# A change to a kernel

A Trainium2 kernel in raw Bass. Each change is traced through the code before it is run; then its result is given, and at the end why.

## The inputs

From the reference program:

~~~python
D_MODEL = 1024
BATCH = 1
SEQ = 256
DEPTH = 2
DEC_BATCH = 8
DEC_SEQ = 4
PAST_LEN = 2048
PAGE_SIZE = 128
N_MIXERS = 2
N_SSM_LAYERS = (DEPTH + 1) // 2
N_NSA_LAYERS = DEPTH // 2
MIX_WIDTH = D_MODEL
N_MEM = 256
MEM_HEADS = 4
MEM_HEAD_DIM = 64
MEM_WIDTH = MEM_HEADS * MEM_HEAD_DIM
SSM_WIDTH = MIX_WIDTH - MEM_WIDTH
SSM_GROUP = 16
SSM_GROUPS = SSM_WIDTH // SSM_GROUP
SSM_STATE = 64
DT_MIN = 1e-3
DT_MAX = 1e-1
NSA_HEAD_DIM = 64
NSA_HEADS = (MIX_WIDTH - MEM_WIDTH) // NSA_HEAD_DIM
NSA_KV_HEADS = 3
NSA_GROUP = NSA_HEADS // NSA_KV_HEADS
NSA_WIDTH = NSA_HEADS * NSA_HEAD_DIM
NSA_KV_WIDTH = NSA_KV_HEADS * 2 * NSA_HEAD_DIM
CMP_BLOCK = 32
CMP_STRIDE = 16
CMP_HIDDEN = 2 * NSA_HEAD_DIM
SEL_BLOCK = 64
SEL_TOP = 16
WINDOW = 512
SLC_Q_BLOCK = 32
WIN_Q_BLOCK = 128
SSM_IN = SSM_WIDTH + MEM_WIDTH
NSA_IN = NSA_WIDTH + 3 * NSA_KV_WIDTH + 3 * NSA_HEADS + MEM_WIDTH
D_FF = -(-8 * D_MODEL // (3 * 256)) * 256
RMS_EPS = 1e-6
NEG = -1e30
BIG = 1e30
~~~

The reference program's inputs, by name, type and shape:

~~~text
x_prompt: float32 [1, 256, 1024]
x_sample: float32 [8, 4, 1024]
mem_prompt: float32 [1, 256, 1024]
state_ssm_re: float32 [1, 8, 48, 64]
state_ssm_im: float32 [1, 8, 48, 64]
cache_cmp_kv: float32 [1, 160, 128, 3, 2, 64]
cache_slc_kv: float32 [1, 160, 128, 3, 2, 64]
cache_win_kv: float32 [1, 8, 512, 3, 2, 64]
cache_mem_kv: float32 [2, 8, 256, 4, 2, 64]
page_table: int32 [8, 16]
norm_mix_pre: float32 [2, 1024]
norm_mix_post: float32 [2, 1024]
norm_ffn_pre: float32 [2, 1024]
norm_ffn_post: float32 [2, 1024]
w_out: float32 [2, 1024, 1024]
w_mem_kv: float32 [2, 1024, 512]
w_ffn_in: float32 [2, 1024, 5632]
w_ffn_out: float32 [2, 2816, 1024]
ssm_w_in: float32 [1, 1024, 1024]
ssm_a_re: float32 [1, 48, 64]
ssm_a_im: float32 [1, 48, 64]
ssm_log_dt: float32 [1, 48]
ssm_b_re: float32 [1, 48, 64, 16]
ssm_b_im: float32 [1, 48, 64, 16]
ssm_c_re: float32 [1, 48, 16, 64]
ssm_c_im: float32 [1, 48, 16, 64]
ssm_d: float32 [1, 768]
ssm_w_glu: float32 [1, 768, 768]
ssm_b_glu: float32 [1, 768]
nsa_w_in: float32 [1, 1024, 2212]
nsa_cmp_pe: float32 [1, 32, 2, 64]
nsa_cmp_w1: float32 [1, 32, 2, 64, 128]
nsa_cmp_b1: float32 [1, 2, 128]
nsa_cmp_w2: float32 [1, 2, 128, 64]
~~~

## The kernel

This version passes the check below. Parts that the changes do not touch are left out, as marked.

~~~python
from contextlib import ExitStack
import concourse.bass as bass
from concourse import mybir
import numpy as np
F32 = mybir.dt.float32
I32 = mybir.dt.int32
ALU = mybir.AluOpType
ACT = mybir.ActivationFunctionType
AX_X = mybir.AxisListType.X
SP, POOL = mybir.EngineType.SP, mybir.EngineType.Pool
P = 128
D = 1024
KC = D // P
TP = 256
B = 8
TS = 4
T = TP + B * TS
FF = 2816
FC = FF // P
# ... lines 20 to 22 left out
SEG = 64
NSEG = TP // SEG
OCT = 8
NO = SC // OCT
H = 3
G = 4
PAGE = 128
NPG = 16
PG_STEP = 4
PAST = NPG * PAGE
NCMP = PAST // 16 - 1
NCP = TP // 16 - 1
WIN = 512
# ... lines 36 to 41 stand in the diff
SEQ_TAB = 2 * np.pi
N_MEM_SLAB, N_IN_SLAB, N_GLU_SLAB, N_OUT_SLAB, N_NSA_SLAB = 2, 4, 3, 4, 9
FI, FO = FC, 2 * KC
C1 = {"ident": (0, 128), "ones": (128, 256), "tau": (256, 320), "halfpi": (320, 321), "eps": (321, 322)}
C1N = 322
_c2 = [("causal", 384), ("cmask_d", 30), ("cmask_m", 30), ("cmp_d", NCMP), ("win_d", WIN), ("new_d", 32),
       ("slope", 3), ("gsel", 4), ("same", 128), ("earlier", 33 * 33), ("spread", 128)]
C2, _at = {}, 0
# ... lines 50 to 60 left out
class Banks:
# ... lines 62 to 69 left out
        trips, per, full0, free0 = self.loop
# ... lines 71 to 75 left out
    def fill(self, pe, key, b, i=None):
        per = self.loop[1][b] if self.loop else 0
        before = self.n_free[b]
        if self.loop:
            pe.wait_ge(self.free[b], i * per + before)
        elif before:
            pe.wait_ge(self.free[b], before)
        self.n_full[b] += 1
        self.n_free[b] += 1
        self.uses[key] = (b, self.n_full[b], per, before)
    def filled(self, ins, key):
        ins.then_inc(self.full[self.uses[key][0]], 1)
    def _value(self, v, per, i):
        return v if not per or i is None else i * per + v
    def take(self, eng, key, i=None):
        b, v, per, _ = self.uses[key]
        eng.wait_ge(self.full[b], self._value(v, per, i))
    def give(self, ins, key):
        ins.then_inc(self.free[self.uses[key][0]], 1)
    def wait_given(self, eng, key, i=None):
        b, _, per, before = self.uses[key]
        eng.wait_ge(self.free[b], self._value(before + 1, per, i))
    def wait_former(self, eng, key, i=None):
        b, _, per, before = self.uses[key]
# ... lines 100 to 109 left out
        i, per, n0 = self.lp
# ... lines 111 to 113 left out
    def tick(self, ins):
        ins.then_inc(self.sem, 1)
        self.n += 1
# ... lines 117 to 121 left out
    def step(self, ins):
        self.tick(ins)
        self.sync()
def trunk_kernel(nc, x_in, mem_in, cst1_in, cst2_in, slcd_in, prm_in, bmat_in, cmat_in, w8_in, wglu_in, wfi_in, wfo_in,
# ... lines 126 to 128 left out
    with ctx:
# ... lines 130 to 136 left out
        M_ = sb("mixed", KC * T)
        HID = sb("hidden", FC * T)
        W_ = sb("slabs", SLOTS * SLAB)
        AR = sb("arena", 12288)
        KV = sb("cmp_kv", 4 * H * NCMP + B * H * 64)
        U = sb("phase", 8704)
# ... lines 143 to 149 left out
        X = X_[:, :].rearrange("p (k t) -> p k t", t=T)
        Hn = Hn_[:, :].rearrange("p (k t) -> p k t", t=T)
        Z = Z_[:, :].rearrange("p (k t) -> p k t", t=T)
        M = M_[:, :].rearrange("p (k t) -> p k t", t=T)
        HD = HID[:, :].rearrange("p (k t) -> p k t", t=T)
# ... lines 155 to 158 left out
        def c2(name):
            a, b = C2[name]
            return XT[:, a:b]
# ... lines 162 to 164 left out
        ident, ones = c1("ident"), c1("ones")
# ... lines 166 to 171 left out
        QMB = AR[:, 9728:10752].rearrange("p (c b r) -> p c b r", c=2, b=B)
        MP = [AR[:, 10752 + 512 * j:11264 + 512 * j].rearrange("p (t n) -> p t n", t=2) for j in range(2)]
        MPT = AR[:, 11776:12288]
        PG = [AR[:, 6144 * s:6144 * s + 6144].rearrange("p (g c h s) -> p g c h s", g=NPG, c=16, h=H) for s in range(2)]
        BT = [HID[:, 3072 * r:3072 * r + 3072].rearrange("p (c n) -> p c n", n=P) for r in range(2)]
        R0 = Z_[:, 8 * T:8 * T + SC * SEG]
        R0S = Z_[:, 8 * T + SC * SEG:8 * T + SC * SEG + SC * B * TS]
        BX = [KV[:, 768 * r:768 * r + 768].rearrange("p (c j) -> p c j", j=32) for r in range(3)]
        BIN = [XT[:, 768 * r:768 * r + 768].rearrange("p (c j) -> p c j", j=32) for r in range(2)]
        W1S = U[:, 0:4096].rearrange("p (c a j f) -> p c a j f", c=2, a=2, j=8)
        COS = U[:, 4096:5632].rearrange("p (c t) -> p c t", t=SEG)
        SIN = U[:, 5632:7168].rearrange("p (c t) -> p c t", t=SEG)
        CM = [U[:, 7168 + 768 * r:7936 + 768 * r].rearrange("p (c j) -> p c j", j=32) for r in range(2)]
# ... lines 185 to 188 left out
        KCT = KV[:, 0:4 * H * NCMP].rearrange("p (b n) -> p b n", b=4)
        VC = KV[:, 4 * H * NCMP:].rearrange("p (b n) -> p b n", b=B)
        HCMP = [sb("cmp_hidden", H * NCMP)[:, :], XT[:, 2048:2048 + H * NCMP]]
        W1P = U[:, 0:4096].rearrange("p (a j f) -> p a j f", a=2, j=16)
        PTC = HID[:, 0:3072].rearrange("p (g q) -> p g q", q=TP)
        SU = [HID[:, 3072 + 768 * r:3840 + 768 * r].rearrange("p (g n) -> p g n", g=2) for r in range(2)]
        KD = HID[:, 4608:6144].rearrange("p (j n) -> p j n", n=TP)
# ... lines 196 to 201 left out
        MISC = HCMP[0]
        GP = MISC[:, 0:72].rearrange("p (t n) -> p t n", t=2)
        GS = MISC[:, 72:108]
        GR = MISC[:, 108:117]
        CMX, CSM = MISC[:, 120:144], MISC[:, 144:168]
        NM, RS, RW = [STAT[:, 80:84], STAT[:, 84:88]], [STAT[:, 88:92], STAT[:, 92:96]], MISC[:, 168:172]
        IMP = MISC[:, 180:279].rearrange("p (h j) -> p h j", h=H)
        MS = MISC[:, 279:378].rearrange("p (h j) -> p h j", h=H)
        NS, SS = STAT[:, 60:69], STAT[:, 69:78]
        QBD = U[:, 8288:8672].rearrange("p (b h r) -> p b h r", b=4, h=H)
        Q0 = Hn_[:, 384:768].rearrange("p (h r) -> p h r", h=H)
        VN = Hn_[:, 768:1152].rearrange("p (j e) -> p j e", e=64)
        PC = Hn_[:, 1152:1536].rearrange("p (h n) -> p h n", h=H)
        PTN = Hn_[:, 1536:1920]
        PCT = Hn_[:, 1920:2304]
        GT = HID[:, 6200:6236].rearrange("p (n g) -> p n g", g=G)
# ... lines 218 to 224 stand in the diff
        WK = AR[:, 0:6144].rearrange("p (b h n) -> p b h n", b=4, h=H)
        WV = AR[:, 6144:12288].rearrange("p (b t n) -> p b t n", b=B, t=4)
        KP = [AR[:, 6144 * s:6144 * s + 6144].rearrange("p (g h n) -> p g h n", g=NPG, h=H) for s in range(2)]
        VP = [AR[:, 3072 * s:3072 * s + 3072].rearrange("p (g n) -> p g n", g=NPG) for s in range(4)]
        BK = [ctx.enter_context(nc.psum_tensor(f"bank{b}", [P, 512], F32)) for b in range(8)]
        banks = Banks([sem(f"bank{b}_full") for b in range(8)], [sem(f"bank{b}_free") for b in range(8)])
        x_loaded, cst_loaded, prm_loaded, smat_loaded = sem("x_loaded"), sem("cst_loaded"), sem("prm_loaded"), sem("smat_loaded")
        memt_loaded, mkv_loaded, w1_loaded = sem("memt_loaded"), sem("mkv_loaded"), sem("w1_loaded")
# ... lines 233 to 251 left out
        kpage_loaded = [[sem(f"key_pages{s}_{c}_loaded") for c in range(2)] for s in range(2)]
        vpage_loaded = [sem(f"value_pages{s}_loaded") for s in range(4)]
        win_used = sem("window_values_used")
        kv_stored, kd_done, kept = sem("kv_stored"), sem("prompt_keys_copied"), sem("slc_values_used")
# ... lines 256 to 262 left out
        def page_numbers(eng, which, b, i, pool_in):
            at = PT[0:1, bass.ds(i * PG_STEP + b * NPG, PG_STEP)]
            return nc.values_load_multi_w_load_instructions(at, engines=[which], min_val=0, max_val=pool_in.shape[0] - 1)[1]
        def page(pool_in, r):
            return pool_in[bass.ds(r, 1), :, :].rearrange("a p n -> p (a n)")
        def load_key_pages(eng, which, b, s):
            with eng.Fori(0, NPG // PG_STEP) as i:
                for u, r in enumerate(page_numbers(eng, which, b, i, slck_in)):
                    lo = 64 * (b % 2)
                    dst = AR[lo:lo + 64, bass.ds(i * (384 * PG_STEP) + (6144 * s + 384 * u), 384)]
                    eng.dma_start(dst, page(slck_in, r)).then_inc(kpage_loaded[s][b % 2], 16)
        def load_value_pages(eng, which, b, s):
            with eng.Fori(0, NPG // PG_STEP) as i:
                for u, r in enumerate(page_numbers(eng, which, b, i, slcv_in)):
                    dst = AR[:, bass.ds(i * (192 * PG_STEP) + (3072 * s + 192 * u), 192)]
                    eng.dma_start(dst, page(slcv_in, r)).then_inc(vpage_loaded[s], 16)
        def wait_value_slot(eng, b):
# ... lines 280 to 284 left out
            else:
                eng.wait_ge(kept, b - 3)
# ... lines 287 to 290 left out
        def release(n, key=None, half=None):
            if key is not None:
                b, v, per, _ = banks.uses[key]
# ... lines 294 to 296 left out
        FIRST = {}
# ... lines 298 to 318 left out
        def _(pe):
# ... lines 320 to 355 left out
            def mem_project(l):
# ... lines 357 to 375 left out
                for c in range(2):
                    for t in range(2):
                        ins = nc.tensor.transpose(BK[b][:, 256 * c + P * t:256 * c + P * t + P],
                                                  MKV[:, t, 256 * c:256 * c + P], ident)
# ... lines 380 to 476 left out
            def compress(u, c, i):
                key = ("hc", u, c)
                banks.fill(pe, key, 5 + c, i)
                if c == 0:
                    pe.wait_ge(page_loaded[u], i * (16 * NPG) + 16 * NPG)
# ... lines 482 to 501 left out
            def channel_mixer(l):
# ... lines 503 to 528 left out
                banks.wait_given(pe, ("fi", l, "last", 1))
# ... lines 530 to 589 left out
            gemm("out", 0, M, KC, N_OUT_SLAB, KC, post=post(1), ready=lambda k: pe.wait_ge(mix_done, k + 1) if k < 6 else None)
# ... lines 591 to 594 left out
            def gates(wt):
# ... lines 596 to 598 left out
                for j, (t0, n) in enumerate(((0, P), (P, P), (TP, B * TS))):
# ... lines 600 to 614 left out
            banks.filled(nc.tensor.matmul(BK[4][:, 0:36], c2("spread")[0:32, :], GS[0:32, :], start=True, stop=True), "rowgates")
# ... lines 616 to 626 left out
            for b3 in range(3):
                key = ("vt", b3)
                banks.fill(pe, key, b3)
                for jj in range(2):
                    for t in range(2):
                        ins = nc.tensor.transpose(BK[b3][:, P * (2 * t + jj):P * (2 * t + jj) + P],
                                                  Z[:, 9 + 2 * b3 + jj, t * P:t * P + P], ident)
# ... lines 634 to 646 left out
            for par in range(2):
                key = ("pcs", par)
                banks.fill(pe, key, 5 + par)
                r = 64 * par
                for t in range(2):
                    for h in range(H):
                        for gg in range(2):
                            n = (t * H + h) * 2 + gg
                            ins = nc.tensor.matmul(BK[5 + par][:, NCP * n:NCP * n + NCP], Z[r:r + 64, 2 * h + gg, t * P:t * P + P],
# ... lines 656 to 658 left out
            for n in range(6):
                key = ("pct", n)
                banks.fill(pe, key, 5 + n % 2)
                for g in range(2):
                    for t in range(2):
                        ins = nc.tensor.transpose(BK[5 + n % 2][0:NCP, 256 * g + P * t:256 * g + P * t + P],
                                                  SCP[:, t, 2 * n + g, :], ident)
# ... lines 666 to 672 left out
            def unit_scores(n):
                h, par, br = n // 4, n // 2 % 2, n % 2
                r = 64 * par
                keys = Z[0:64, 9 + 3 * br + h, 0:TP] if par == 0 else KD[64:128, 3 * br + h, :]
                for gg in range(2):
# ... lines 678 to 681 left out
                    banks.filled(nc.tensor.matmul(BK[b][:, P:P + TP], Z[r:r + 64, 2 * h + gg, P:TP], keys, start=True, stop=True), key)
            def unit_turn(n):
                pe.wait_ge(u_prob, n + 1)
                for gg in range(2):
                    key = ("ut", n, gg)
                    banks.fill(pe, key, 4 + gg)
                    for j in range(3):
                        ins = nc.tensor.transpose(BK[4 + gg][:, P * j:P * j + P], SU[n % 2][:, gg, P * j:P * j + P], ident)
                    banks.filled(ins, key)
            def unit_pv(n):
                h, par, br = n // 4, n // 2 % 2, n % 2
                r = 64 * par
                if n % 4 == 0:
                    banks.fill(pe, ("po", h), 6)
                if br == 0:
                    for gg in range(2):
                        nc.tensor.matmul(BK[6][r:r + 64, TP * gg:TP * gg + TP], VCP[0:NCP, 64 * h:64 * h + 64],
                                         PTC[0:NCP, 4 * h + par + 2 * gg, :], start=(gg == 0), stop=False, skip_group_check=True)
                for gg in range(2):
                    banks.wait_given(pe, ("ut", n, gg))
                    nc.tensor.matmul(BK[6][r:r + 64, TP * gg:TP * gg + TP], VT[:, 0, 3 * br + h, :], PTU[n % 2][:, gg, 0:TP],
                                     start=False, stop=False, skip_group_check=True)
                    ins = nc.tensor.matmul(BK[6][r:r + 64, TP * gg + P:TP * gg + TP], VT[:, 1, 3 * br + h, :],
                                           PTU[n % 2][:, gg, TP:TP + P], start=False, stop=(br == 1), skip_group_check=True)
# ... lines 706 to 731 left out
            for j3 in range(2):
                key = ("vn", j3)
                banks.fill(pe, key, 4 + j3)
                for j in range(3):
                    ins = nc.tensor.transpose(BK[4 + j3][0:32, P * j:P * j + P], Z[:, 9 + 3 * j3 + j, TP:T], ident)
# ... lines 737 to 739 left out
            for j in range(6):
                ins = nc.tensor.matmul(BK[0][:, 32 * j:32 * j + 32], Q0[0:64, j % 3, :], Z[0:64, 9 + j, TP:T], start=True, stop=True)
            banks.filled(ins, "snew")
            banks.fill(pe, "scs", 1)
            for b in range(4):
                for h in range(H):
                    ins = nc.tensor.matmul(BK[1][32 * b:32 * b + 32, P * h:P * h + NCMP], QBD[:, b, h, :],
                                           KCT[:, b, NCMP * h:NCMP * h + NCMP], start=True, stop=True)
# ... lines 748 to 750 left out
                key = ("sws", h)
                banks.fill(pe, key, (2, 3, 4)[h])
                for b in range(4):
                    ins = nc.tensor.matmul(BK[(2, 3, 4)[h]][32 * b:32 * b + 32, :], QBD[:, b, h, :], WK[:, b, h, :],
                                           start=True, stop=True)
                banks.filled(ins, key)
            pe.wait_ge(imp_done, 1)
# ... lines 758 to 766 stand in the diff
                key = ("swt", t)
                banks.fill(pe, key, t % 4)
                for h in range(H):
                    if t < 4:
                        ins = nc.tensor.transpose(BK[t % 4][:, P * h:P * h + P], SW[:, h, P * t:P * t + P], ident)
                    else:
                        ins = nc.tensor.transpose(BK[t % 4][0:32, P * h:P * h + P], SW[:, h, WIN:WIN + 32], ident)
# ... lines 774 to 801 stand in the diff
                banks.fill(pe, key, g % 4)
                for h in range(H):
                    if g == 0:
                        pe.wait_ge(ss_prob, h + 1)
                    ins = nc.tensor.transpose(BK[g % 4][:, P * h:P * h + P], S_SLC[:, h, P * g:P * g + P], ident)
                banks.filled(ins, key)
            banks.fill(pe, ("st", NPG), 4)
# ... lines 809 to 832 stand in the diff
                norm_chunk(6, m)
            channel_mixer(1)
        S5 = SP5[:, :].rearrange("p (n c) -> p n c", c=SC)
        DT, TH, RR, U1, T0, T1, T2, CRE, CIM, CARRY0, CARRY1, T3, T4 = (S5[:, j, :] for j in range(13))
        CARRY = S5[:, 9:11, :]
        CB = STAT[:, 0:2]
        BLEND = STAT[:, 2:18]
        NMAX, RSUM, RINV = STAT[:, 20:22], STAT[:, 24:26], STAT[:, 28:30]
        ZERO = STAT[:, 40:56].rearrange("p (r c) -> p r c", r=2)
        H0 = pr("h0").rearrange("p (r c b) -> p r c b", r=2, c=SC)
        MAGIC = 1.5 * 2.0 ** 23
# ... lines 844 to 849 stand in the diff
            act.dma_start(U[:, 0:4096], w1s_in).then_inc(w1_loaded, 16)
            act.dma_start(AR[:, 0:4096], memk_in[0]).then_inc(mkv_loaded, 16)
            act.dma_start(AR[:, 4096:8192], memv_in[0]).then_inc(mkv_loaded, 16)
            act.wait_ge(x_loaded, 16)
            def squares(norm, m):
                A(Hn[:, m, :], X[:, m, :], ACT.Square).then_inc(sq_done, 1)
            def root(norm):
# ... lines 857 to 872 left out
            def mem_attend(l):
# ... lines 874 to 894 left out
                for r in range(2):
                    o = BK[3][64 * r:64 * r + 64, 0:128].rearrange("p (c b g) -> p c b g", c=2, b=B)[:, :, :, 4 * r:4 * r + 4]
                    d = M[64 * r:64 * r + 64, 6:8, TP:T].rearrange("p c (b t) -> p c b t", b=B)
# ... lines 898 to 900 left out
            def turned(l, hd):
# ... lines 902 to 904 left out
                if hd % 2 == 1:
                    key = ("mo", l, hd // 2)
                    banks.take(act, key)
                    banks.give(A(M[:, 6 + hd // 2, 0:TP], BK[3][:, 0:TP], ACT.Copy), key)
# ... lines 909 to 914 left out
            def channel_mixer(l):
                def silu(u, i=None):
                    key = ("fi", l, u if i is not None else "last", 0)
                    up = ("fi", l, u if i is not None else "last", 1)
# ... lines 919 to 922 left out
                with act.Fori(0, FI // SLOTS) as i:
# ... lines 924 to 942 left out
            for r in range(2):
                for part in range(2):
# ... lines 945 to 947 left out
                    for q in range(4):
                        dst = BT[r][32 * q:32 * q + 32, :, :].rearrange("p (k q) n -> p k q n", q=4)[:, 4 * part:4 * part + nk, q, :]
                        src = BK[banks.uses[key][0]][32 * q:32 * q + 32, 0:P * nk].rearrange("p (k n) -> p k n", n=P)
                        ins = A(dst, src, ACT.Copy)
                    banks.give(ins, key)
            mem_attend(0)
            def hidden(u, c, i):
                key = ("hc", u, c)
                banks.take(act, key, i)
                src = BK[5 + c][:, 0:387].rearrange("p (h n) -> p h n", n=129)[:, :, 1:1 + NCMP]
                banks.give(A(HCMP[c].rearrange("p (h n) -> p h n", h=H), src, ACT.Gelu_apprx_tanh, bias=CB[:, c:c + 1]), key)
            def keys_out(u, i):
                banks.take(act, ("ck", u), i)
                dst = KCT[64 * u:64 * u + 64, bass.ds(i, 1), :].rearrange("p a n -> p (a n)")
                banks.give(A(dst, BK[7][64 * u:64 * u + 64, 0:H * NCMP], ACT.Copy), ("ck", u))
            def values_out(u, i):
                banks.take(act, ("cv", u), i)
                dst = VC[0:NCMP, bass.ds(i * 2 + u, 1), :].rearrange("p a n -> p (a n)")
                banks.give(A(dst, BK[7][0:NCMP, 0:H * 64], ACT.Copy), ("cv", u))
            banks.wait_given(act, "pe")
            with act.Fori(0, 4) as i:
# ... lines 969 to 991 left out
            C = lambda out, in_: A(out, in_, ACT.Copy)
# ... lines 993 to 1008 left out
            for b3 in range(3):
                banks.take(act, ("vt", b3))
                src = BK[b3][:, :].rearrange("p (t j n) -> p t j n", t=2, j=2)[:, :, :, 64:128]
                banks.give(C(VT[:, :, 2 * b3:2 * b3 + 2, :], src), ("vt", b3))
            banks.take(act, "pck")
            banks.give(C(KCP, BK[3][:, 0:H * NCP]), "pck")
            banks.take(act, "pcv")
            banks.give(C(VCP[0:NCP, :], BK[4][0:NCP, 0:H * 64]), "pcv")
            act.wait_ge(cp_scored, 1)
            A(SCP, SCP, ACT.Exp).then_inc(cp_exp, 1)
            for n in range(6):
                banks.take(act, ("pct", n))
                banks.give(C(PTC[0:NCP, 2 * n:2 * n + 2, :].rearrange("p g q -> p (g q)"), BK[5 + n % 2][0:NCP, :]), ("pct", n))
            def scores_out(step):
                b, c, h = step // 12, step // 3 % 4, step % 3
                banks.take(act, ("sk", step))
                banks.give(C(S_SLC[32 * b:32 * b + 32, h, WIN * c:WIN * c + WIN], BK[7][32 * b:32 * b + 32, :]), ("sk", step))
            for n in range(14):
# ... lines 1027 to 1036 left out
                if 1 <= n < 13:
                    for gg in range(2):
                        key = ("ut", n - 1, gg)
                        banks.take(act, key)
                        banks.give(C(PTU[(n - 1) % 2][:, gg, :], BK[4 + gg][:, 0:3 * P]), key)
                if n >= 2:
                    scores_out(4 * (n - 2) + 1)
                if n >= 2 and (n - 2) % 4 == 3:
                    h = (n - 2) // 4
                    banks.take(act, ("po", h))
                    banks.give(C(M[:, 2 * h:2 * h + 2, 0:TP], BK[6][:, :].rearrange("p (c n) -> p c n", c=2)), ("po", h))
                for j in range(2 if n >= 2 else 0):
                    scores_out(4 * (n - 2) + 2 + j)
            for j3 in range(2):
                banks.take(act, ("vn", j3))
                src = BK[4 + j3][0:32, 0:3 * P].rearrange("p (j n) -> p j n", j=3)[:, :, 64:128]
                banks.give(C(VN[0:32, 3 * j3:3 * j3 + 3, :], src), ("vn", j3))
            def row_exp(buf, j0, started, n, done):
                act.wait_ge(started, n)
                for h in range(H):
                    ins = A(buf(h), buf(h), ACT.Exp, bias=NS[:, j0 + h:j0 + h + 1], accum_out=SS[:, j0 + h:j0 + h + 1])
                ins.then_inc(done, 1)
# ... lines 1059 to 1068 stand in the diff
                act.wait_ge(ss_max, h + 1)
# ... lines 1070 to 1078 stand in the diff
            root(5)
            for m in range(KC):
                act.wait_ge(x_done, 2 * KC + m + 1)
                squares(6, m)
            root(6)
            channel_mixer(1)
            root(7)
        @block.gpsimd
        def _(pool):
            tt = nc.gpsimd.tensor_tensor
            ch = Chain(pool, pool_seq)
            nc.gpsimd.memset(HID[:, 0:6144], 0.0).then_inc(bt_cleared, 1)
            def query_blocks(l, zq):
# ... lines 1092 to 1094 left out
                for c in range(2):
                    for r in range(2):
                        dst = at(QMB[64 * r:64 * r + 64, c, :, :], 4 * r, [[72, B], [1, TS]])
                        src = Z[64 * r:64 * r + 64, zq + c, TP:T].rearrange("p (b t) -> p b t", b=B)
                        ins = nc.gpsimd.tensor_copy(dst, src)
# ... lines 1100 to 1107 left out
            def states(o, width, cos, sin, sample, wait):
# ... lines 1109 to 1122 left out
                ch.tick(tt(hi, hi, tb, ALU.add))
                ch.sync()
                if sample:
                    for r in range(2):
                        src = sh(hb[:, 512 * r:512 * r + nn])[:, :, :, TS - 1]
                        ins = nc.gpsimd.tensor_copy(H0[:, r, OCT * o:OCT * o + OCT, :], src)
                else:
                    src = hb.rearrange("p (r c t) -> p r c t", r=2, c=OCT)[:, :, :, SEG - 1]
                    ins = tt(CARRY[:, :, OCT * o:OCT * o + OCT], src, ZERO, ALU.add)
                ins.then_inc(h5_done, 1)
            pool.wait_ge(trig_done, 2)
            with pool.Fori(0, NSEG) as i:
                ch.begin_loop(i, 6 * NO)
                for o in range(NO):
                    b, v, per, _ = banks.uses["y0"]
# ... lines 1138 to 1142 left out
            def few(x, o):
                return x[:, OCT * o:OCT * o + OCT, 0:TS].unsqueeze(2).to_broadcast([P, OCT, B, TS])
            banks.take(pool, "y2", NSEG - 1)
            for o in range(NO):
                if o == 2:
                    banks.take(pool, "u0")
                states(o, B * TS, few(COS, o), few(SIN, o), True, NO * NSEG + o + 1)
# ... lines 1150 to 1161 left out
        def _(dve):
            V = nc.vector
            ch = Chain(dve, dve_seq)
            tt, ts, stt = V.tensor_tensor, V.tensor_scalar, V.scalar_tensor_tensor
            def mean_square(norm):
# ... lines 1167 to 1169 left out
                banks.give(ts(RST[:, :], BK[7][:, 0:T], 1.0 / D, EPS, ALU.mult, ALU.add), key)
            def pre_norm(norm):
                mean_square(norm)
                dve.wait_ge(rt_done, norm + 1)
                ch.step(V.reciprocal(RST[:, :], RST[:, :]))
# ... lines 1175 to 1177 left out
            def post_norm(norm):
                mean_square(norm)
                dve.wait_ge(rt_done, norm + 1)
                ch.step(V.reciprocal(RST[:, :], RST[:, :]))
# ... lines 1182 to 1184 left out
                for k in range(KC):
                    tt(X[:, k, :], X[:, k, :], Z[:, k, :], ALU.add).then_inc(x_done, 1)
            def mem_soft(l):
                for hd in range(5):
# ... lines 1189 to 1194 left out
                    V.tensor_reduce(NMAX[:, 0:n], BK[b][:, 0:256 * n].rearrange("p (t n) -> p t n", n=256), AX_X,
                                    ALU.max, negate=True).then_inc(nmax_done, 1)
                    banks.wait_given(dve, key)
                    ch.step(V.reciprocal(RINV[:, 0:n], RSUM[:, 0:n]))
                    for t in range(n):
                        ins = ts(MP[b][:, t, :], MP[b][:, t, :], RINV[:, t:t + 1], None, ALU.mult)
                        if t == n - 1:
                            ins.then_inc(prob_done, 1)
            def channel_mixer(l):
                def gate(u, i=None):
                    key = ("fi", l, u if i is not None else "last", 0)
                    up = ("fi", l, u if i is not None else "last", 1)
                    banks.wait_given(dve, key, i)
                    banks.take(dve, up, i)
                    dst = HD[:, FI - 1, :] if i is None else HD[:, bass.ds(i * SLOTS + u, 1), :].rearrange("p a n -> p (a n)")
                    banks.give(tt(dst, Z[:, 8 + u % SLOTS, :], BK[2 * (u % SLOTS) + 1][:, 0:T], ALU.mult), up)
                with dve.Fori(0, FI // SLOTS) as i:
# ... lines 1212 to 1220 left out
            ch.step(ts(U1, TH, 1.0 / (2 * np.pi), None, ALU.mult))
            ch.step(ts(T1, U1, MAGIC, MAGIC, ALU.add, ALU.subtract))
# ... lines 1223 to 1225 left out
            ch.step(tt(SIN, U1.unsqueeze(2).to_broadcast(shape), c1("tau").unsqueeze(1).to_broadcast(shape), ALU.mult))
            ch.step(ts(COS, SIN, MAGIC, MAGIC, ALU.add, ALU.subtract))
            ch.step(tt(SIN, SIN, COS, ALU.subtract))
            stt(COS, SIN, 0.25, SIN, ALU.is_gt, ALU.subtract).then_inc(trig_arg, 1)
# ... lines 1230 to 1232 left out
            ch.tick(V.tensor_copy(r0, RR.unsqueeze(2).to_broadcast(shape)))
            ch.tick(V.tensor_copy(r0s, RR.unsqueeze(2).unsqueeze(3).to_broadcast([P, SC, B, TS])))
            ch.sync()
            ch.tick(V.memset(r0[:, :, 0], 0.0))
            ch.tick(V.memset(r0s[:, :, :, 0], 0.0))
            for r in range(2):
                ch.tick(tt(H0[:, r, :, :], H0[:, r, :, :], RR.unsqueeze(2).to_broadcast([P, SC, B]), ALU.mult))
# ... lines 1240 to 1245 left out
            ch.tick(ts(T1, T1, -1.0, None, ALU.add))
            ch.step(tt(T3, T3, T4, ALU.add))
            ch.tick(V.reciprocal(T3, T3))
# ... lines 1249 to 1269 left out
            tt(BX[1], BX[1], BX[2], ALU.add).then_inc(bx_done, 1)
# ... lines 1271 to 1275 left out
            def scan_unit(o, key, width, cos, sin, sample, i, before):
# ... lines 1277 to 1312 left out
                V.tensor_tensor_scan(w[:, 512:512 + nn], d0, w[:, 512:512 + nn], 0.0, ALU.mult, ALU.add).then_inc(scanned, 1)
            def y_unit(o, key, width, i):
                banks.take(dve, key, i)
                for ku in range(2):
                    k = 2 * o + ku
                    z = Z[:, k, TP:T] if i is None else Z[:, k, bass.ds(i * SEG, SEG)]
                    ins = stt(z, z, pr("d")[:, k:k + 1], BK[4][:, ku * width:ku * width + width], ALU.mult, ALU.add)
# ... lines 1320 to 1323 left out
            with dve.Fori(0, NSEG) as i:
# ... lines 1325 to 1332 left out
            def few(x, o):
                return x[:, OCT * o:OCT * o + OCT, 0:TS].unsqueeze(2).to_broadcast([P, OCT, B, TS])
            for o in range(NO):
                scan_unit(o, f"t5{o}", B * TS, few(COS, o), few(SIN, o), True, None, NO * NSEG + (o - 1 if o == 2 else 0))
                y_unit(o, f"u{o}", B * TS, None)
            for m in range(6):
                banks.wait_given(dve, ("glu", 0, m))
                tt(M[:, m, :], Hn[:, m, :], Z[:, m, :], ALU.mult).then_inc(mix_done, 1)
# ... lines 1341 to 1348 left out
            banks.give(tt(GT, BK[4][:, 0:36].rearrange("p (n g) -> p n g", g=G),
                          c2("gsel").unsqueeze(1).to_broadcast([P, 9, G]), ALU.mult), "rowgates")
            banks.wait_given(dve, "rowgates")
            ch.tick(V.tensor_reduce(GR, GT, AX_X, ALU.add))
            for m in range(9, 15):
                banks.wait_given(dve, ("in", 1, m))
            V.tensor_copy(KD[64:128, :, :], Z[0:64, 9:15, 0:TP]).then_inc(kd_done, 1)
            ch.step(V.memset(QBD, 0.0))
            for g in range(G):
                src = Z[64 * (g % 2):64 * (g % 2) + 64, g // 2:6:2, TP:T]
                for c in range(2):
                    dst = QBD[64 * c:64 * c + 64, :, :, 16 * c + 4 * g:16 * c + 4 * g + 4]
                    ins = V.tensor_copy(dst, src.rearrange("p h (b c t) -> p b h c t", b=4, c=2)[:, :, :, c, :])
# ... lines 1362 to 1366 left out
            cd = c2("cmask_d").rearrange("p (t n) -> p t n", t=2)
            cm = c2("cmask_m").rearrange("p (t n) -> p t n", t=2)
            for par in range(2):
                key = ("pcs", par)
                banks.take(dve, key)
                v = BK[5 + par][:, 0:12 * NCP].rearrange("p (t h g n) -> p t h g n", t=2, h=H, g=2)
                for h in range(H):
                    for gg in range(2):
                        hd = 4 * h + par + 2 * gg
                        ins = stt(SCP[:, :, hd, :], cd, slopes[hd], v[:, :, h, gg, :], ALU.mult, ALU.add)
# ... lines 1377 to 1385 left out
            ch.step(V.tensor_reduce(CMX, scp, AX_X, ALU.max, negate=True))
            tt(scp, scp, CMX.unsqueeze(2).to_broadcast(full), ALU.add).then_inc(cp_scored, 1)
            dve.wait_ge(cp_exp, 1)
            ch.step(tt(SCP, SCP, cm.unsqueeze(2).to_broadcast([P, 2, 12, NCP]), ALU.mult))
            ch.step(V.tensor_reduce(CSM, scp, AX_X, ALU.add))
            ch.step(ts(CSM, CSM, 1e-30, None, ALU.max))
            ch.step(V.reciprocal(CSM, CSM))
            banks.wait_given(dve, "gates")
            ch.step(tt(CSM.rearrange("p (t g) -> p t g", t=2), CSM.rearrange("p (t g) -> p t g", t=2), GP[:, :, 0:12], ALU.mult))
            tt(scp, scp, CSM.unsqueeze(2).to_broadcast(full), ALU.mult).then_inc(cp_prob, 1)
            def unit_max(n):
                h, par = n // 4, n // 2 % 2
# ... lines 1398 to 1401 left out
                for gg in range(2):
                    banks.take(dve, ("us", n, gg))
                    banks.give(stt(s[:, gg, :], c2("causal"), slopes[4 * h + par + 2 * gg], BK[2 * (n % 2) + gg][:, 0:3 * P],
                                   ALU.mult, ALU.add), ("us", n, gg))
                for gg in range(2):
                    banks.wait_given(dve, ("us", n, gg))
                ch.step(V.tensor_reduce(NM[n % 2][:, 0:2], s[:, :, 0:P], AX_X, ALU.max, negate=True))
                V.tensor_reduce(NM[n % 2][:, 2:4], s[:, :, P:3 * P], AX_X, ALU.max, negate=True).then_inc(u_max, 1)
            def unit_prob(n):
                h, par, br = n // 4, n // 2 % 2, n % 2
# ... lines 1412 to 1414 left out
                ch.step(V.reciprocal(RW, RS[n % 2]))
                o = (1 + br) * 12 + 4 * h + par
                rw = RW.rearrange("p (t g) -> p t g", t=2)
                ch.step(tt(rw, rw, GP[:, :, o:o + 3:2], ALU.mult))
                for gg in range(2):
                    for t in range(2):
                        s = SU[n % 2][:, gg, P * t:P * t + P * (t + 1)]
                        ins = ts(s, s, RW[:, 2 * t + gg:2 * t + gg + 1], None, ALU.mult)
# ... lines 1423 to 1431 left out
            for g in range(G):
                src = Z[64 * (g % 2):64 * (g % 2) + 64, g // 2:6:2, TP:T]
                dst = Q0[0:64, :, :].rearrange("p h (b g t) -> p h b g t", b=B, g=G)[:, :, :, g, :]
                ins = V.tensor_copy(dst, src.rearrange("p h (b t) -> p h b t", b=B))
# ... lines 1436 to 1438 left out
            slope = c2("slope")
            banks.take(dve, "snew")
            for j in range(6):
                dst = SNEW[:, j, :] if j < 3 else SW[:, j - 3, WIN:WIN + 32]
                ins = stt(dst, c2("new_d"), slope[:, j % 3:j % 3 + 1], BK[0][:, 32 * j:32 * j + 32], ALU.mult, ALU.add)
# ... lines 1444 to 1448 left out
            ch.tick(V.memset(PC[:, :, NCMP], 0.0))
            for h in range(H):
                ins = stt(PC[:, h, 0:NCMP], c2("cmp_d"), slope[:, h:h + 1], BK[1][:, P * h:P * h + NCMP], ALU.mult, ALU.add)
# ... lines 1452 to 1456 left out
            V.tensor_reduce(NS[:, 6:9], PC[:, :, 0:NCMP], AX_X, ALU.max, negate=True).then_inc(sc_max, 1)
            for h in range(H):
                banks.take(dve, ("sws", h))
                banks.give(stt(SW[:, h, 0:WIN], c2("win_d"), slope[:, h:h + 1], BK[(2, 3, 4)[h]][:, :], ALU.mult, ALU.add), ("sws", h))
# ... lines 1461 to 1463 left out
            V.tensor_reduce(NS[:, 3:6], SW, AX_X, ALU.max, negate=True).then_inc(sw_max, 1)
            dve.wait_ge(sc_exp, 1)
            ch.step(V.reciprocal(SS[:, 6:9], SS[:, 6:9]))
            for h in range(H):
                ch.tick(ts(PC[:, h, 0:NCMP], PC[:, h, 0:NCMP], SS[:, 6 + h:7 + h], None, ALU.mult))
            ch.sync()
            pc4 = PC.rearrange("p h (j n) -> p h j n", n=4)
            ch.step(V.tensor_reduce(IMP[:, :, 0:NBLK], pc4, AX_X, ALU.add))
            tt(IMP[:, :, 1:NBLK], IMP[:, :, 1:NBLK], pc4[:, :, 0:NBLK - 1, 3], ALU.add).then_inc(imp_done, 1)
            dve.wait_ge(imp_done, 1)
            for h in range(H):
                ins = ts(PC[:, h, 0:NCMP], PC[:, h, 0:NCMP], GR[:, h:h + 1], None, ALU.mult)
# ... lines 1476 to 1479 left out
            ch.step(V.reciprocal(SS[:, 3:6], SS[:, 3:6]))
            ch.step(tt(SS[:, 3:6], SS[:, 3:6], GR[:, 6:9], ALU.mult))
            for h in range(H):
                ins = ts(SW[:, h, :], SW[:, h, :], SS[:, 3 + h:4 + h], None, ALU.mult)
                if h < 2:
                    ch.tick(ins)
            ins.then_inc(sw_prob, 1)
            banks.take(dve, "imp")
            banks.give(V.tensor_copy(IMP[:, :, 0:NBLK], BK[5][:, 0:H * NBLK].rearrange("p (h j) -> p h j", h=H)), "imp")
            banks.wait_given(dve, "imp")
# ... lines 1490 to 1504 stand in the diff
                if n < H:
                    s = S_SLC[:, n, :]
                    ch.tick(stt(s[:, 0:PAST], SLCD, slope[:, n:n + 1], s[:, 0:PAST], ALU.mult, ALU.add))
                    ch.tick(V.tensor_copy(s[:, PAST:PAST + 32], SNEW[:, n, :]))
                    ch.sync()
                    blk = s[:, 0:PAST].rearrange("p (j i) -> p j i", i=64)
                    ch.step(tt(blk, blk, MS[:, n, 0:NBLK].unsqueeze(2).to_broadcast([P, NBLK, 64]), ALU.add))
                    V.tensor_reduce(NS[:, n:n + 1], s, AX_X, ALU.max, negate=True).then_inc(ss_max, 1)
                if n:
                    dve.wait_ge(ss_exp, n)
                    ch.step(V.reciprocal(SS[:, n - 1:n], SS[:, n - 1:n]))
                    ch.step(tt(SS[:, n - 1:n], SS[:, n - 1:n], GR[:, 2 + n:3 + n], ALU.mult))
                    s = S_SLC[:, n - 1, :]
# ... lines 1518 to 1533 stand in the diff
            post_norm(7)
        @block.sync
        def _(sp):
            sources = {}
            for l in range(2):
                base8 = 0 if l == 0 else 10
                for s in range(N_MEM_SLAB):
# ... lines 1541 to 1551 left out
            def wait_release(n):
                for l in range(2):
                    first = FIRST["fi", l]
                    if first <= n < first + FI // SLOTS * SLOTS:
                        s, v, per = released[first + (n - first) % SLOTS]
                        sp.wait_ge(s, v + per * ((n - first) // SLOTS))
                        return
                s, v, _ = released[n]
                sp.wait_ge(s, v)
            def load(n):
                if n >= SLOTS:
                    wait_release(n - SLOTS)
                src, w = sources[n]
                sp.dma_start(W[:, n % SLOTS, 0:w], src).then_inc(slab_loaded[n % SLOTS], 16)
# ... lines 1566 to 1568 left out
            def load_mixer_in(l):
                first = FIRST["fi", l]
                for u in range(SLOTS):
                    load(first + u)
                with sp.Fori(0, FI // SLOTS - 1) as i:
                    for u in range(SLOTS):
                        s, v, per = released[first + u]
                        sp.wait_ge(s, i * per + v)
                        src = wfi_in[l, bass.ds(i * SLOTS + (SLOTS + u), 1), :, :].rearrange("a p n -> p (a n)")
                        sp.dma_start(W[:, (first + u) % SLOTS, :], src).then_inc(slab_loaded[(first + u) % SLOTS], 16)
                for n in range(first + FI // SLOTS * SLOTS, first + FI):
# ... lines 1580 to 1586 left out
            sp.dma_start(U[:, 7168:8704], cmat_in).then_inc(smat_loaded, 16)
# ... lines 1588 to 1599 left out
            def load_pages(b, s):
                with sp.Fori(0, NPG // PG_STEP) as i:
                    for u, r in enumerate(page_numbers(sp, SP, b, i, cmp_in)):
                        dst = AR[:, bass.ds(i * (384 * PG_STEP) + (6144 * s + 384 * u), 384)]
                        sp.dma_start(dst, page(cmp_in, r)).then_inc(page_loaded[s], 16)
# ... lines 1605 to 1621 left out
            sp.dma_start(U[:, 0:4096], w1p_in).then_inc(w1p_loaded, 16)
# ... lines 1623 to 1655 left out
_OUTS = [("y", (P, KC * T)), ("state_prompt", (P, 2, SC)), ("state_sample", (P, 2 * SC * B)),
         ("kv", (P, 9 * T)), ("win_old", (B, WIN - TS, H * 128)), ("mem_kv", (2, P, 2 * 512))]
def _constants():
    f = np.float32
    c1 = np.zeros((P, C1N), f)
    c1[:, slice(*C1["ident"])] = np.eye(P)
# ... lines 1662 to 1665 left out
    c2 = np.zeros((P, C2N), f)
    q = np.arange(P)[:, None]
    def put(name, v):
        c2[:, slice(*C2[name])] = np.broadcast_to(v, (P, C2[name][1] - C2[name][0]))
    k = np.arange(256)[None, :]
    d0 = np.where(k[:, :P] <= q, k[:, :P] - q, NEG)
    d1 = np.where(k <= P + q, k - P - q, NEG)
# ... lines 1673 to 1675 left out
    put("cmask_d", np.where(dist >= 0, -dist, NEG))
    put("cmask_m", dist >= 0)
    g, t = (q // 4) % 4, q % 4
    put("cmp_d", 16 * np.arange(NCMP)[None, :] + 31 - PAST - t)
    w = np.arange(WIN)[None, :]
    put("win_d", np.where(w > t, w - WIN - t, NEG))
    bt = np.arange(32)[None, :]
    put("new_d", np.where((bt // 4 == q // 16) & (bt % 4 <= t), bt % 4 - t, NEG))
    slopes = np.exp2(-8.0 * (np.arange(12) + 1.0) / 12).reshape(H, G)
# ... lines 1685 to 1688 left out
    put("earlier", (j[None, :] < j[:, None]).reshape(1, -1))
# ... lines 1690 to 1694 left out
    return c1, c2, slcd
def kernel(**inputs):
# ... lines 1697 to 1706 left out
    c1, c2, slcd = _constants()
# ... lines 1708 to 1778 left out
~~~

## The check

Each version is built for the chip and then run in the instruction-level simulator with its race detector on. The run must end, and the outputs must be finite and agree with the reference within bounds. A version can fail by a data race, a semaphore race, a deadlock, NaN or inf, wrong values, a read of memory that it has not written, or a refusal by the build. The simulator fills memory that was never written with NaN and refuses most reads of bytes that still belong to an earlier tile.

## Change 1, to the kernel above

~~~diff
--- before.py
+++ after.py
@@ -36,6 +36,7 @@
 NROW = 128
 NBLK = PAST // 64
 NEG = -1e30
+TAKEN = -1e30
 EPS = 1e-6
 SLOTS = 3
 SLAB = 2048
@@ -218,7 +219,8 @@
         SW = HID[:, 0:3 * 544].rearrange("p (h n) -> p h n", h=H)
         PTW = HID[:, 1632:3168].rearrange("p (t n) -> p t n", t=4)
         S_SLC = U[:, 0:3 * 2080].rearrange("p (h n) -> p h n", h=H)
-        RK = [HID[:, 3200 + 1089 * r:4289 + 1089 * r].rearrange("p (j i) -> p j i", i=33) for r in range(2)]
+        TOP = MISC[:, 172:180]
+        SO = U[:, 0:768].rearrange("p (c n) -> p c n", c=4)
         SNEW = HID[:, 6240:6336].rearrange("p (h n) -> p h n", h=H)
         PTS = HID[:, 0:6144]
         SLCD = U[:, 6240:6240 + PAST]
@@ -758,9 +760,10 @@
             banks.fill(pe, "imp", 5)
             banks.filled(nc.tensor.matmul(BK[5][:, 0:96], c2("same"), IMP[:, :, 0:32], start=True, stop=True), "imp")
             pe.wait_ge(sc_prob, 1)
-            banks.fill(pe, "sct", 7)
+            banks.wait_given(pe, "imp")
+            banks.fill(pe, "sct", 5)
             for h in range(H):
-                ins = nc.tensor.transpose(BK[7][0:NCMP, P * h:P * h + P], PC[:, h, 0:NCMP], ident)
+                ins = nc.tensor.transpose(BK[5][0:NCMP, P * h:P * h + P], PC[:, h, 0:NCMP], ident)
             banks.filled(ins, "sct")
             pe.wait_ge(sw_prob, 1)
             for t in range(5):
@@ -774,28 +777,21 @@
                 banks.filled(ins, key)
             for j3 in range(2):
                 banks.wait_given(pe, ("vn", j3))
-            banks.fill(pe, "so", 6)
-            def new_values(br, first):
-                for h in range(H):
-                    ins = nc.tensor.matmul(BK[6][0:64, P * h:P * h + P], VN[0:32, 3 * br + h, :], PTN[0:32, P * h:P * h + P],
-                                           start=(first and h == 0), stop=(not first), skip_group_check=True)
-                return ins
-            banks.wait_given(pe, ("swt", 4))
-            new_values(1, True)
+            banks.fill(pe, "so0", 6)
+            banks.fill(pe, "so1", 7)
+            def seq_pv(b, probs, values, first=False, last=False):
+                r = 64 * (b % 2)
+                out = BK[6 + b // 4][r:r + 48, 192 * (b // 2 % 2):192 * (b // 2 % 2) + 192]
+                return nc.tensor.matmul(out, probs[:, 48 * b:48 * b + 48], values, start=first, stop=last, skip_group_check=True)
             banks.wait_given(pe, "sct")
             for b in range(B):
-                for h in range(H):
-                    o = P * h + 16 * b
-                    nc.tensor.matmul(BK[6][0:64, o:o + 16], VC[0:NCMP, b, 64 * h:64 * h + 64], PCT[0:NCMP, o:o + 16],
-                                     start=False, stop=False, skip_group_check=True)
-            for t in range(4):
+                seq_pv(b, PCT[0:NCMP, :], VC[0:NCMP, b, :], first=True)
+            for t in range(5):
                 banks.wait_given(pe, ("swt", t))
             for b in range(B):
-                for h in range(H):
-                    o = P * h + 16 * b
-                    for t in range(4):
-                        ins = nc.tensor.matmul(BK[6][0:64, o:o + 16], WV[:, b, t, 64 * h:64 * h + 64], PTW[:, t, o:o + 16],
-                                               start=False, stop=False, skip_group_check=True)
+                seq_pv(b, PTN[0:32, :], VN[0:32, 3:6, :])
+                for t in range(4):
+                    ins = seq_pv(b, PTW[:, t, :], WV[:, b, t, :])
             ins.then_inc(win_used, 1)
             for g in range(NPG):
                 key = ("st", g)
@@ -809,24 +805,30 @@
             for h in range(H):
                 ins = nc.tensor.transpose(BK[4][0:32, P * h:P * h + P], S_SLC[:, h, PAST:PAST + 32], ident)
             banks.filled(ins, ("st", NPG))
-            for g in range(NPG - 4, NPG):
+            for g in range(NPG - 4, NPG + 1):
                 banks.wait_given(pe, ("st", g))
-            with pe.Fori(0, B // 4) as i:
-                for u in range(4):
-                    pe.wait_ge(vpage_loaded[u], i * 256 + 256)
-                    for h in range(H):
-                        for g in range(NPG):
-                            ins = nc.tensor.matmul(BK[6][0:64, bass.ds(i * 64 + (P * h + 16 * u), 16)],
-                                                   VP[u][:, g, 64 * h:64 * h + 64],
-                                                   PTS[:, bass.ds(i * 64 + (384 * g + P * h + 16 * u), 16)],
-                                                   start=False, stop=False, skip_group_check=True)
-                    ins.then_inc(kept, 1)
-            banks.wait_given(pe, ("st", NPG))
-            banks.filled(new_values(0, False), "so")
+            for b in range(B):
+                pe.wait_ge(vpage_loaded[b % 4], 256 * (b // 4 + 1))
+                for g in range(NPG):
+                    ins = seq_pv(b, PTS[:, 384 * g:384 * g + 384], VP[b % 4][:, g, :])
+                ins.then_inc(kept, 1)
+                ins = seq_pv(b, PTN[0:32, :], VN[0:32, 0:3, :], last=True)
+                if b % 4 == 3:
+                    banks.filled(ins, f"so{b // 4}")
+            banks.fill(pe, "sot", 5)
+            for b in range(B):
+                if b % 4 == 0:
+                    banks.wait_given(pe, f"so{b // 4}")
+                r = 64 * (b % 2)
+                for h in range(H):
+                    ins = nc.tensor.matmul(BK[5][0:64, P * h + 16 * b:P * h + 16 * b + 16],
+                                           SO[r:r + 48, b // 2, 64 * h:64 * h + 64], ident[r:r + 48, r + 16 * h:r + 16 * h + 16],
+                                           start=True, stop=True)
+            banks.filled(ins, "sot")
             for c in range(3):
                 banks.wait_given(pe, ("mo", 1, c))
                 banks.wait_given(pe, ("po", c))
-            banks.wait_given(pe, "so")
+            banks.wait_given(pe, "sot")
             gemm("out", 1, M, KC, N_OUT_SLAB, KC, post=post(5))
             norm_chunk(5, 7)
             for m in range(KC):
@@ -844,6 +846,10 @@
         TWO_PI = 6.283185
         def at(ap, off, dims):
             return bass.AP(ap.tensor, ap.offset + off, [list(ap.ap[0])] + dims)
+        def by_head(x):
+            return x.rearrange("p (h b r) -> p b h r", h=H, b=B)
+        def by_seq(x):
+            return x.rearrange("p (b h r) -> p b h r", h=H, b=B)
         @block.scalar
         def _(act):
             A = nc.scalar.activation
@@ -1059,10 +1065,11 @@
             row_exp(lambda h: PC[:, h, 0:NCMP], 6, sc_max, 1, sc_exp)
             row_exp(lambda h: SW[:, h, :], 3, sw_max, 1, sw_exp)
             banks.take(act, "sct")
-            banks.give(C(PCT[0:NCMP, :], BK[7][0:NCMP, 0:384]), "sct")
+            banks.give(C(by_seq(PCT[0:NCMP, :]), by_head(BK[5][0:NCMP, 0:384])), "sct")
             for t in range(5):
                 banks.take(act, ("swt", t))
-                ins = C(PTW[:, t, :], BK[t % 4][:, 0:384]) if t < 4 else C(PTN[0:32, :], BK[t % 4][0:32, 0:384])
+                n, dst = (P, PTW[:, t, :]) if t < 4 else (32, PTN[0:32, :])
+                ins = C(by_seq(dst), by_head(BK[t % 4][0:n, 0:384]))
                 banks.give(ins, ("swt", t))
             act.wait_ge(win_used, 1)
             for h in range(H):
@@ -1070,9 +1077,9 @@
                 A(S_SLC[:, h, :], S_SLC[:, h, :], ACT.Exp, bias=NS[:, h:h + 1], accum_out=SS[:, h:h + 1]).then_inc(ss_exp, 1)
             for g in range(0, NPG, 2):
                 banks.take(act, ("st", g))
-                banks.give(C(PTS[:, 384 * g:384 * g + 384], BK[g % 4][:, 0:384]), ("st", g))
+                banks.give(C(by_seq(PTS[:, 384 * g:384 * g + 384]), by_head(BK[g % 4][:, 0:384])), ("st", g))
             banks.take(act, ("st", NPG))
-            banks.give(C(PTN[0:32, :], BK[4][0:32, 0:384]), ("st", NPG))
+            banks.give(C(by_seq(PTN[0:32, :]), by_head(BK[4][0:32, 0:384])), ("st", NPG))
             act.wait_ge(kv_stored, 16)
             for m in range(KC):
                 out_evac("out", 1, 5, m)
@@ -1490,15 +1497,11 @@
             ch.tick(V.memset(IMP[:, :, 0:1], -NEG))
             ch.tick(V.memset(IMP[:, :, NBLK - 1:NBLK + 1], -NEG))
             ch.sync()
-            sq = [P, NBLK + 1, NBLK + 1]
             for h in range(H):
-                other, own = IMP[:, h, :].unsqueeze(1).to_broadcast(sq), IMP[:, h, :].unsqueeze(2).to_broadcast(sq)
-                ch.tick(tt(RK[0], other, own, ALU.is_gt))
-                ch.step(tt(RK[1], other, own, ALU.is_equal))
-                ch.step(tt(RK[1], RK[1], c2("earlier").rearrange("p (j i) -> p j i", i=33), ALU.mult))
-                ch.step(tt(RK[0], RK[0], RK[1], ALU.add))
-                ch.step(V.tensor_reduce(MS[:, h, :], RK[0], AX_X, ALU.add))
-            ch.step(ts(MS, MS, 15.5, NEG, ALU.is_gt, ALU.mult))
+                for _ in range(2):
+                    ch.step(V.max(TOP, IMP[:, h, :]))
+                    ch.step(V.match_replace(IMP[:, h, :], TOP, IMP[:, h, :], TAKEN))
+            ch.step(ts(MS, IMP, 0.5 * TAKEN, NEG, ALU.is_gt, ALU.mult))
             banks.wait_given(dve, ("sk", 47))
             dve.wait_ge(slcd_loaded, 16)
             for n in range(H + 1):
@@ -1518,16 +1521,24 @@
                     ts(s, s, SS[:, n - 1:n], None, ALU.mult).then_inc(ss_prob, 1)
             for g in range(1, NPG, 2):
                 banks.take(dve, ("st", g))
-                banks.give(V.tensor_copy(PTS[:, 384 * g:384 * g + 384], BK[g % 4][:, 0:384]), ("st", g))
-            banks.take(dve, "so")
+                banks.give(V.tensor_copy(by_seq(PTS[:, 384 * g:384 * g + 384]), by_head(BK[g % 4][:, 0:384])), ("st", g))
+            for q in range(2):
+                banks.take(dve, f"so{q}")
+                for r in (0, 64):
+                    ins = V.tensor_copy(SO[r:r + 48, 2 * q:2 * q + 2, :].rearrange("p c n -> p (c n)"), BK[6 + q][r:r + 48, 0:384])
+                    if r:
+                        banks.give(ins, f"so{q}")
+                    else:
+                        ch.tick(ins)
+            banks.take(dve, "sot")
             for g in range(G):
-                src = BK[6][0:64, 0:384].rearrange("p (h b g t) -> p h b g t", h=H, b=B, g=G)[:, :, :, g, :]
+                src = BK[5][0:64, 0:384].rearrange("p (h b g t) -> p h b g t", h=H, b=B, g=G)[:, :, :, g, :]
                 dst = M[64 * (g % 2):64 * (g % 2) + 64, g // 2:6:2, TP:T].rearrange("p h (b t) -> p h b t", b=B)
                 ins = V.tensor_copy(dst, src)
                 if g < 3:
                     ch.tick(ins)
                 else:
-                    banks.give(ins, "so")
+                    banks.give(ins, "sot")
             post_norm(5)
             pre_norm(6)
             channel_mixer(1)
~~~

### Trace

1. Hunks in order.
   - `TAKEN = -1e30` is new.
   - The `RK` pair in HID goes; `TOP = MISC[:, 172:180]` and `SO = U[:, 0:768]` come.
   - PE: `sct` moves from bank 7 to bank 5 behind a wait on `imp`.
   - PE: the sample output is now query-major, `so0` in bank 6 for b = 0..3 and `so1` in bank 7 for b = 4..7, through `seq_pv`. A `sot` pass in bank 5 turns it back.
   - The selected-value `Fori` is unrolled.
   - ACT and DVE: `by_head`/`by_seq` reorder PCT, PTW, PTN and PTS from (h b r) to (b h r).
   - DVE: the rank count becomes two rounds of `V.max` and `V.match_replace`.
   - DVE: copies from banks 6 and 7 into SO, then from bank 5 into M.

2. Selection. IMP has 33 values per head, three of them set to `-NEG` = 1e30. Round 1 puts the top 8 in TOP and replaces them with -1e30; round 2 does the next 8. Sixteen are taken, equal to SEL_TOP. `ts(MS, IMP, 0.5 * TAKEN, NEG, ALU.is_gt, ALU.mult)` gives 0 for a taken block (-1e30 > -5e29 is false) and NEG otherwise. The old threshold 15.5 on rank also kept ranks 0..15, so this agrees. Each op is a `ch.step`, which orders the in-place chain. TOP lies between RW (ends at 172) and IMP (starts at 180); no other printed slice of `MISC` overlaps it.

3. Does moving `sct` to bank 5 lock up? PE fills `imp`, waits `sc_prob`, then waits for `imp` to be given. DVE gives `imp` after `sw_prob`, which needs ACT's exp of SW. ACT reaches `banks.take(act, "sct")` only after both `row_exp` calls, so that exp does not depend on `sct`. No cycle. Bank 7 for `so1` was last used by `sk`, whose 48 steps end at n = 13 in ACT's loop (4*11+3 = 47), before those exps. It frees.

4. Layout. `by_head` reads a bank as h, b, r with r = 16 and presents b, h, r; `by_seq` writes columns 48*b + 16*h + r. So `probs[:, 48 * b:48 * b + 48]` is all three heads of sequence b. `seq_pv` then gives 48 rows by 192 columns, all heads against all heads' values; only the diagonal blocks are wanted. K agrees in each call: 127 for PCT with VC, 32 for PTN with VN, 128 for PTW with WV and PTS with VP. `VN[0:32, 3:6, :]` carries free dims 3 by 64 against an output of 192, the same count; whether the builder minds the dim split is not printed.

5. Placement. For b = 0..3 the bank is 6: b=0 rows 0..47, columns 0..191; b=1 rows 64..111, columns 0..191; b=2 rows 0..47, columns 192..383; b=3 rows 64..111, columns 192..383. Bank 7 repeats this for 4..7. Thus b=0 and b=2 share a bank and the same quadrants 0 and 1; b=1 and b=3 share quadrants 2 and 3.

6. What does `start` do to a neighbour here? The first loop is `seq_pv(b, PCT[0:NCMP, :], VC[0:NCMP, b, :], first=True)` for all b, so every one carries `start=first`. The Trainium skill (PSUM page) states that a starting matmul clears the written bits over the whole 2 KiB bank on each quadrant written, and that a later non-starting matmul overwrites where the bit is clear. By hand on bank 6:
   - b=0: bits of quadrants 0 and 1 cleared, columns 0..191 written and set.
   - b=1: the same on quadrants 2 and 3.
   - b=2: bits of quadrants 0 and 1 cleared for all 512 columns, columns 0..191 included; then 192..383 set. The data of b=0 stays, its bits are gone.
   - b=3: the same loss for b=1.

   Then the second loop runs `seq_pv(0, PTN[0:32, :], VN[0:32, 3:6, :])` with start False. Columns 0..191 have clear bits, so the matmul overwrites b=0's compressed term and sets the bits; PTW, PTS and the final PTN matmuls add correctly after that. For b=2 the bits are set and the compressed term survives. In bank 7, b=4 and b=5 lose theirs, b=6 and b=7 keep it.

7. Could something close that? `skip_group_check=True` silences a group check and changes no bits. The removed code set start only for `first and h == 0`, a single start in the bank, and the kept `unit_pv` uses `start=(gg == 0)` for two column halves sharing a bank. Nothing between the two loops re-adds the compressed term, and no zeroing is printed. So the gated compressed-attention output is lost for sequences 0, 1, 4 and 5: finite, and far above rounding.

8. Remaining counts. `vpage_loaded[b % 4]` waits 256*(b//4+1): 16 pages at 16 make 256, so b=0 asks 256 and b=4 asks 512. `kept` rises once per b on the last PTS matmul, matching `eng.wait_ge(kept, b - 3)`: slot reuse at b=4 needs 1. The waits on `st` 12..16 cover every PTS block by PE's bank reuse, and PTN. PTN's rewrite by ACT comes after `act.wait_ge(win_used, 1)`, and that increment sits on the last window matmul, behind all PTN reads.

9. SO overlays S_SLC in U. DVE writes it after taking `so0`, raised by PE after all transposes of S_SLC; ACT's exps precede those. PE reads SO only at rows 0..47 and 64..111, exactly the rows copied, after `wait_given` on `so0` or `so1`. Index c = b//2 agrees with `2 * q:2 * q + 2`. The identity slice `ident[r:r + 48, r + 16 * h:...]` picks rows 16h..16h+15, so `sot` restores (h b r) columns. Each `sot` matmul starts, but none accumulates over another, so cleared bits do no harm there.

10. A second doubt: `sot` alternates row position 0 and 64 (K = 48) while all outputs land in bank 5 rows 0..63. The Trainium skill (PSUM page) warns that two TensorE writes from different row tiles into one bank and quadrant collide on the chip. Nothing printed separates them except PE's queue. Whether the race detector models that overlap is not shown, so this stays possible rather than certain.

11. Weighing. Certain on every schedule: the repeated `start` in a shared bank and quadrant drops the compressed term for four of eight sample sequences, which reach M, the residual stream and `y`. Possible: a reported PSUM conflict in `sot`, and a refusal over dims. No hang, unwritten read or NaN was found. The forecast is a run that ends with finite but wrong values.

Verdict before the run: it gives wrong values (chance of passing: 4 in 100).

### Result

The version failed with a data race.

~~~text
PsumBankConflict: PSUM bank conflict (core 0): PE WRITE(bank5) and the earlier PE WRITE(bank5) both use PSUM bank 5, partitions 0-31, and nothing orders them: the earlier instruction is PE instruction #2591 and engine PE is only synchronized with PE instructions through #2520. PSUM collision: two Tensor Engine matmuls from different row tiles (stationary operands at SBUF partitions 0 and 64, tiling mode 64x64) write the same PSUM bank quadrant (partitions 0-63 and 0-63) without ordering. The PE array runs different row tiles of one tiling mode concurrently; on trn2 this is NRT error 1004 (PSUM_COLLISION) at 4 or more fp32 columns per matmul and silently wrong sums at 1-2 columns.
Prior Instruction I-2511 :  PE Matmult out=[dt.float32@bank5_set+256:[[512, 64], [1, 16]]] in=[dt.float32@cst1_set+32:[[322, 48], [1, 16]], dt.float32@phase_set+128:[[8704, 48], [1, 64]]] start_tensor_calc=True stop_tensor_calc=True tile_size=(64, 64) tile_position=(0, 0) 
Current Instruction I-2512 :  PE Matmult out=[dt.float32@bank5_set+16:[[512, 64], [1, 16]]] in=[dt.float32@cst1_set+20672:[[322, 48], [1, 16]], dt.float32@phase_set+557056:[[8704, 48], [1, 64]]] start_tensor_calc=True stop_tensor_calc=True tile_size=(64, 64) tile_position=(64, 0) 
~~~

## Trying a fix

Step 10 found it: I-2511 reads `SO` and `ident` from partition 0, I-2512 from partition 64, both writing bank5 partitions 0-63. The repair supplies one row tile for `sot`. Step 6's repeated `start` is mended too, since it would show next as wrong values.

~~~diff
--- before.py
+++ after.py
@@ -221,5 +221,5 @@
         S_SLC = U[:, 0:3 * 2080].rearrange("p (h n) -> p h n", h=H)
         TOP = MISC[:, 172:180]
-        SO = U[:, 0:768].rearrange("p (c n) -> p c n", c=4)
+        SO = U[:, 0:1536].rearrange("p (c n) -> p c n", c=B)
         SNEW = HID[:, 6240:6336].rearrange("p (h n) -> p h n", h=H)
         PTS = HID[:, 0:6144]
@@ -786,5 +786,5 @@
             banks.wait_given(pe, "sct")
             for b in range(B):
-                seq_pv(b, PCT[0:NCMP, :], VC[0:NCMP, b, :], first=True)
+                seq_pv(b, PCT[0:NCMP, :], VC[0:NCMP, b, :], first=(b % 4 < 2))
             for t in range(5):
                 banks.wait_given(pe, ("swt", t))
@@ -820,8 +820,7 @@
                 if b % 4 == 0:
                     banks.wait_given(pe, f"so{b // 4}")
-                r = 64 * (b % 2)
                 for h in range(H):
                     ins = nc.tensor.matmul(BK[5][0:64, P * h + 16 * b:P * h + 16 * b + 16],
-                                           SO[r:r + 48, b // 2, 64 * h:64 * h + 64], ident[r:r + 48, r + 16 * h:r + 16 * h + 16],
+                                           SO[0:48, b, 64 * h:64 * h + 64], ident[0:48, 16 * h:16 * h + 16],
                                            start=True, stop=True)
             banks.filled(ins, "sot")
@@ -1526,5 +1525,6 @@
                 banks.take(dve, f"so{q}")
                 for r in (0, 64):
-                    ins = V.tensor_copy(SO[r:r + 48, 2 * q:2 * q + 2, :].rearrange("p c n -> p (c n)"), BK[6 + q][r:r + 48, 0:384])
+                    b0 = 4 * q + r // 64
+                    ins = V.tensor_copy(SO[0:48, b0:b0 + 3:2, :], BK[6 + q][r:r + 48, 0:384].rearrange("p (c n) -> p c n", c=2))
                     if r:
                         banks.give(ins, f"so{q}")
~~~

DVE now copies both partition halves of banks 6 and 7 to rows 0..47 of `SO`, so every `sot` matmul uses one row tile. `SO` grows to 1536 columns, still inside the dead `S_SLC`, and semaphore counts stay. Starts at b = 0, 1, 4, 5 clear each bank's quadrants once, keeping all compressed terms. The remaining risks are the semantics of `V.match_replace` on the tied 1e30 values and the partition shift from 64 to 0; both look modest. Chance of passing: 85 in 100.

The patched version passed the check.

The run confirms that the patched version builds, ends without a reported race and agrees with the reference; it was not run on a chip. The patch cures the fault: each `sot` matmul now reads from partition 0, with no added wait. It gives up the two row tiles, and so their overlap, and doubles the columns of `SO`. The changed `first` was not tested alone, so the damage by the repeated start stays argued, not measured.

## Why change 1 failed

The rule is in the message and on the Trainium skill's page about PSUM: different row tiles of one tiling mode may not write one PSUM bank quadrant at the same time, and software must order them; disjoint columns do not help. Before the change there was no `sot` pass: each matmul that built the sample output, all of them into bank 6, took its contraction rows from partition 0, as in `VN[0:32, ...]` and `VC[0:NCMP, ...]`. A chip would be harmed too: both sources give error 1004 from 4 fp32 columns, and each `sot` matmul of the failing version writes 16. No chip run is shown.

The trace in hindsight. Step 10 found the right pair and the right rule, then left it "possible rather than certain" because "Whether the race detector models that overlap is not shown". Step 11 therefore ranked it below wrong values. The check, however, runs with its race detector on and names a race as a failure, and the printed `r = 64 * (b % 2)` with a fixed `BK[5][0:64, ...]` leaves the pair unordered on every schedule. A race reported during the run also comes before any comparison of outputs, which step 11 did not weigh.

Steps 6 and 7 hold by the skill page, but the wrong values themselves were not run. The patched version does not have this fault: `first=(b % 4 < 2)` starts only b = 0, 1, 4 and 5, and b = 2, 3, 6 and 7 find clear bits and overwrite.

Step 2 says the selection "agrees" without testing ties among the three 1e30 entries; the patched version keeps those lines and passed.

To carry over. When a change makes matmuls read their contraction rows from different start partitions, check that two row tiles of one tiling mode never write one PSUM bank quadrant without a wait or an explicit drain between them. Count such a pair, of one tiling mode and unordered, as a certain failure, met before any wrong values.
